# A change to a kernel

A Trainium2 kernel in raw Bass. Each change is traced through the code before it is run; then its result is given, and at the end why.

## The inputs

From the reference program:

~~~python
D_MODEL = 2048
BATCH = 1
SEQ = 256
DEPTH = 1
MIX_WIDTH = D_MODEL
ATTN_WIDTH = MIX_WIDTH // 2
SSM_WIDTH = MIX_WIDTH - ATTN_WIDTH
ATTN_HEAD_DIM = 128
ATTN_HEADS = ATTN_WIDTH // ATTN_HEAD_DIM
MOBA_BLOCK = 256
MOBA_TOPK = 3
Q_CHUNK = 32
SSM_HEAD_DIM = 64
SSM_HEADS = SSM_WIDTH // SSM_HEAD_DIM
SSM_GROUPS = 2
SSM_HEADS_PER_GROUP = SSM_HEADS // SSM_GROUPS
SSM_STATE = 128
SSM_CONV = 4
SSD_CHUNK = 128
XBC_WIDTH = SSM_WIDTH + 2 * SSM_GROUPS * SSM_STATE
IN_COLS = 3 * ATTN_WIDTH + SSM_WIDTH + XBC_WIDTH + SSM_HEADS
SPLIT_POINTS = (ATTN_WIDTH, 2 * ATTN_WIDTH, 3 * ATTN_WIDTH,
                3 * ATTN_WIDTH + SSM_WIDTH, 3 * ATTN_WIDTH + SSM_WIDTH + XBC_WIDTH)
D_FF = 5632
FFN_CONV = 3
EPS = 1e-6
N_META = 16
CONV_W = D_MODEL // 2
N_CONV_GROUPS = 16
CONV_K = 3
RWKV_W = D_MODEL // 2
HEAD_N = 64
N_RWKV_HEADS = RWKV_W // HEAD_N
DECAY_LORA = 96
AAA_LORA = 96
GATE_LORA = 256
FFN_K = 3
RMS_EPS = 1e-6
GN_EPS = 64e-5
DECAY_SCALE = math.exp(-0.5)
def setup_inputs(seed=0):
    out = dict(first_inputs(seed))
    for name, value in second_inputs(seed + 1).items():
        if name != "x":
            out[name + "_2"] = value
    return out
def setup_inputs(seed=0):
    import zlib
    import numpy as np
    out = dict(_drawn_inputs(seed))
    spreads = {}
    factors = {'q_norm_w': 8.0,
     'k_norm_w': 8.0,
     'ssm_norm_w': 3.129,
     'norm2_w': 3.046,
     'ffn_conv_b': 3.011,
     'w_decay_up_2': 126.365,
     'a_up_2': 4.12,
     'a0_2': 3.118,
     'k_k_2': 200.0,
     'k_a_2': 8.184,
     'ln_x_w_2': 200.0,
     'ln_x_b_2': 200.0,
     'meta_tokens_2': 3.142,
     'g_pre_mix_2': 4.021,
     'r_k_2': 7.415,
     'g_post_mix_2': 7.663,
     'g_pre_ffn_2': 5.379,
     'g_post_ffn_2': 7.916,
     'w0_2': 8.0}
    for name, (base, spread) in spreads.items():
        noise = np.random.default_rng([zlib.crc32(name.encode()), seed]).standard_normal(out[name].shape)
        drawn = base * np.exp(spread * noise) if base else spread * noise
        out[name] = __import__('jax').numpy.asarray(drawn.astype(out[name].dtype))
    for name, factor in factors.items():
        out[name] = (out[name] * factor).astype(out[name].dtype)
    return out
~~~

## The kernel

This version passes the check below. Parts that the changes do not touch are left out, as marked.

~~~python
import math
from contextlib import ExitStack
import concourse.bass as bass
from concourse import mybir
ALU = mybir.AluOpType
ACT = mybir.ActivationFunctionType
F32 = mybir.dt.float32
F32R = mybir.dt.float32r
AX_X = mybir.AxisListType.X
P = 128
BIG = 1.0e30
class Semaphores:
# ... lines 13 to 21 left out
    def at(self, name, again=0):
        return self.sem, again * len(self.names) + (self.start + self.names.index(name) + 1)
# ... lines 24 to 37 left out
):
# ... lines 39 to 75 left out
    S = Semaphores(nc)
    landed = [S[f"raw_landed_{j}"] for j in range(NSLOT)]
    rw_pe = [Tally(S[f"rw_tensor_{x}"], "scores l2 l2t tbt l4 l4t p2m l8 p3m ta p4m tk lp pn tv tm akv "
                                        "tr tb um step0 step1 step2") for x in range(2)]
# ... lines 80 to 94 left out
        before = int(name[1]) if what in ("sq", "add", "ss") else HI_NORMS.index(name)
# ... lines 96 to 111 left out
        at = sum(r[1] for r in rows)
# ... lines 113 to 228 left out
    for at, names in enumerate((("l2", "l2t", "l4", "l4t"), ("l8", "lp", "pn", "tt"))):
# ... lines 230 to 292 left out
        table, ends, at, want = [], [], 0, 0
# ... lines 294 to 341 left out
    with nc.Block() as block:
# ... lines 343 to 569 left out
        def _(act):
# ... lines 571 to 897 left out
            hi_group(u + 16)
            low_out(Z_B, c_a0, 8)
            def kk_square(q):
                act.wait_ge(S["kk_scaled"], 2 * q + 2)
                act.activation(scratch(q), M["kk_cur"][:], ACT.Square).then_inc(S["kk_sq"], 1)
            def kk_root(q):
                act.wait_ge(S["kk_max"], q + 1)
                act.activation(scratch(q), scratch(q), ACT.Ln).then_inc(S["kk_root"], 1)
                act.wait_ge(S["kk_root"], 2 * q + 1)
                act.activation(scratch(q), scratch(q), ACT.Exp, scale=-0.5) \
                    .then_inc(S["kk_root"], 1)
            uc = u + 20
            uo = stream.unit0["out2"]
            def decay_exp(dst, src, t, sign):
                act.activation(Z[:, dst, t], Z[:, src, t], ACT.Exp, scale=sign * DECAY) \
                    .then_inc(S["decay_exp"], 1)
            first, others = slice(0, 2), slice(2, RW)
            kk_square(0)
            act.wait_ge(S["decay_prev"], 1)
            decay_exp(Z_A, Z_A, first, -1)
            decay_exp(Z_K, Z_R, first, 1)
            decay_exp(Z_R, Z_R, first, -1)
            hi(uc, 0)
            kk_root(0)
            hi(uc + 1, 1)
            act.dma_start(M["w_low"][:], g_up_2.rearrange("(a p) n -> p a n", p=P)) \
                .then_inc(S["low_landed"], 16)
            act.wait_ge(S["decay_prev"], 2)
            decay_exp(Z_A, Z_A, others, -1)
            hi(uc + 2, 2)
            decay_exp(Z_K, Z_R, others, 1)
            hi(uc + 3, 3)
            decay_exp(Z_R, Z_R, others, -1)
            for n in range(4, BEFORE_LOOP):
                hi(uc + n, n % 4)
            now = [0]
            def until(slot):
                while now[0] < slot:
                    yield
            def gn_square(q):
                act.wait_ge(S["gn_centred"], q + 1)
                act.activation(M["t2"][:], heads(Z_A, q), ACT.Square).then_inc(S["gn_sq"], 1)
            def gn_root(q):
                act.wait_ge(S["gn_used"], q + 1)
                act.activation(M["t2"][:], M["t2"][:], ACT.Ln).then_inc(S["gn_root"], 1)
                act.wait_ge(S["gn_root"], 2 * q + 1)
                act.activation(M["t2"][:], M["t2"][:], ACT.Exp, scale=-0.5) \
                    .then_inc(S["gn_root"], 1)
            def kk_roots():
                for q in range(1, 4):
                    yield from until(K_SQUARE[q])
                    kk_square(q)
                    yield from until(K_ROOT[q])
                    kk_root(q)
            def gn_roots():
                for q in range(3):
                    yield from until(G_BEGIN[q] + 2)
                    gn_square(q)
                    yield from until(G_ROOT[q])
                    gn_root(q)
            def conv_hi(tiles):
                y = y_conv(tiles.start, tiles.stop - tiles.start)
                act.activation(MIX_HI[:, tiles], y[:, :, TC3], ACT.Copy) \
                    .then_inc(S["mix_hi"], 1)
            def first_conv_hi():
                yield from until(LAST_UNIT_0 + 1)
                act.wait_ge(S["cv_done"], 2)
                act.wait_ge(S["unit_used"], uo - 3)
                conv_hi(slice(0, 4))
            side = [kk_roots(), gn_roots(), first_conv_hi()]
            def serve():
                for n, s in HI_SLOT.items():
                    if s == now[0]:
                        hi(uc + n, n % 4)
                for steps in side:
                    next(steps, None)
                now[0] += 1
            def stage(x, i, st):
                pe_at, dve_at, done_at = rw_pe[x].at, rw_dve[x].at, S[f"rw_scalar_{x}"]
                if st == 1:
                    act.wait_ge(*dve_at("l2_out", i))
                    act.activation(M["l2t"][0:RB], four(4, P), ACT.Copy).then_inc(done_at, 1)
                    act.wait_ge(*pe_at("tbt", i))
                    act.activation(M["b_tok"][0:RB], psum[0:RB, 7, 0:256], ACT.Copy) \
                        .then_inc(done_at, 1)
                elif st == 2:
                    act.wait_ge(*dve_at("p2", i))
                    act.activation(M["l4"][0:RB], four(4, 0), ACT.Copy).then_inc(done_at, 1)
                elif st == 3:
                    act.wait_ge(*dve_at("p3", i))
                    act.activation(M["l8"][0:RB], four(4, 0), ACT.Copy).then_inc(done_at, 1)
                    act.activation(M["rhs"][0:RB, :, 0:64],
                                   psum[0:RB, 4, 256:512].rearrange("p (h k) -> p h k", k=64),
                                   ACT.Copy).then_inc(done_at, 1)
                elif st == 5:
                    act.wait_ge(*dve_at("lp", i))
                    act.activation(M["pn"][0:RB], four(4, P), ACT.Copy).then_inc(done_at, 1)
                    act.activation(M["kv_tok"][0:RB, 1], psum[0:RB, 4, 256:512], ACT.Copy) \
                        .then_inc(done_at, 1)
                elif st == 6:
                    act.wait_ge(*dve_at("t", i))
                    act.activation(M["rhs"][0:RB, :, 64:P],
                                   psum[0:RB, 4, P:P + 256].rearrange("p (h k) -> p h k", k=64),
                                   ACT.Copy).then_inc(done_at, 1)
# ... lines 1002 to 1008 stand in the diff
            assert now[0] == N_SLOT
            for n, s in HI_SLOT.items():
                if s >= N_SLOT:
                    hi(uc + n, n % 4)
            act.wait_ge(S["cv_done"], 4)
            conv_hi(slice(4, 8))
            hi(uo + 4, 0)
            hi(uo + 5, 1)
            gn_square(3)
            hi(uo + 6, 2)
            hi(uo + 7, 3)
            act.wait_ge(S["gn_done"], 3)
            act.activation(MIX_HI[:, 8:14], Z[:, Z_A, 0:6, PAD + T0 - LEAD:RT], ACT.Copy) \
                .then_inc(S["mix_hi"], 1)
            hi(uo + 8, 0)
            hi(uo + 9, 1)
            gn_root(3)
            hi(uo + 10, 2)
            hi(uo + 11, 3)
            hi_group(uo + 12)
            act.wait_ge(S["gn_done"], 4)
            act.activation(MIX_HI[:, 14:16], Z[:, Z_A, 6:8, PAD + T0 - LEAD:RT], ACT.Copy) \
                .then_inc(S["mix_hi"], 1)
            go = stream.group0["out2"]
            hi_group(uo + 16)
            for d in range(8):
                if d < 7:
                    hi(uo + 20 + 2 * d, 2 * d % 4)
                    hi(uo + 21 + 2 * d, (2 * d + 1) % 4)
                if d == 1:
                    act.activation(head_par[:, 3:4], ones[:, 0:1], ACT.Sqrt) \
                        .then_inc(S["root_table"], 1)
                mixed, sq, n = M["mixed"], M["squares2"], T3
                if d % 2 == 0 and d < 6:
                    continue
                if d == 7:
                    act.wait_ge(S["last_column"], 2)
                    act.activation(sq[:, 6, 0:n], mixed[:, 14, TC3], ACT.Square) \
                        .then_inc(S["mix_sq"], 1)
                    hi(uo + 34, 2)
                    act.wait_ge(S["evicted"], go + 16)
                    act.activation(sq[:, 7, 0:n], mixed[:, 15, TC3], ACT.Square) \
                        .then_inc(S["mix_sq"], 1)
                    continue
                act.wait_ge(S["evicted"], go + 9 + d)
                if d < 6:
                    t = slice(2 * d - 2, 2 * d + 2)
                    half = sq[:, 0:4, 0:n] if d == 1 else sq[:, 4:8, 0:n]
                    if d == 5:
                        act.wait_ge(S["mix_add"], 1)
                else:
                    t = slice(2 * d, 2 * d + 2)
                    half = sq[:, 2 * d - 8:2 * d - 6, 0:n]
                    act.wait_ge(S["mix_add"], 2)
                act.activation(half, mixed[:, t, TC3], ACT.Square).then_inc(S["mix_sq"], 1)
                act.wait_ge(S["mix_sq"], (d + 1) // 2 if d < 6 else d - 2)
                for k in range(t.start, t.stop):
                    act.activation(mixed[:, k, TC3], mixed[:, k, TC3], ACT.Identity,
                                   scale=col(c_postmix + k)).then_inc(S["mix_scaled"], 1)
            act.wait_ge(*norm_at("n3", "ss", 1))
            act.wait_ge(S["root_table"], 2)
            act.activation(rstd[:, 0:T3], psum[:, 7, 0:T3], ACT.Sqrt, scale=1.0 / D,
                           bias=head_par[:, 5:6]).then_inc(S["post_norm"], 1)
            act.wait_ge(S["mix_sq"], 6)
            for k in (14, 15):
                act.activation(M["mixed"][:, k, TC3], M["mixed"][:, k, TC3], ACT.Identity,
                               scale=col(c_postmix + k)).then_inc(S["mix_scaled"], 1)
            hi(uo + 35, 3)
            u = stream.unit0["ffn2"]
            def tiles_hi(g):
                for k in range(4 * g, 4 * g + 4):
                    act.wait_ge(S["post"], 4 + g if g else k + 1)
                    act.activation(MIX_HI[:, k], resid[:, k, TC3], ACT.Identity,
                                   scale=col(c_preffn + k)).then_inc(S["norm_hi"], 1)
            def pre_square(j):
                if j >= 2:
                    act.wait_ge(S["pre_add"], j - 1)
                half = M["squares2"][:, 0:4] if j == 0 else M["squares2"][:, 4:8]
                if j == 0:
                    act.wait_ge(*norm_at("n3", "ss", 1))
# ... lines 1089 to 1108 left out
        def _(dve):
# ... lines 1110 to 1877 left out
                    yield from until(GE[f"c{q}"] + 1)
                    dve.wait_ge(S["evicted"], gc + LOOP_IN2.index(f"c{q}") + 1)
                    dve.tensor_tensor(gate_c[:, :, TCS], gate_c[:, :, TCS], over(rstd[:, TCS], 1, 2),
                                      ALU.mult).then_inc(S["cv_step"], 1)
                    yield from until(GE[f"h{q}"] + 1)
                    dve.wait_ge(S["evicted"], gc + LOOP_IN2.index(f"h{q}") + 1)
                    yield from conv_taps(q)
            def y_of(q):
                return heads(Z_A, q)[:, :, PAD:RT]
            def gn_centre(q):
                b = 2 if q < 3 else 4
                dve.wait_ge(S["gn_mean"], q + 1)
                dve.scalar_tensor_tensor(out=y_of(q), in0=psum[:, b:b + 2, 0:T2], scalar=-1.0 / 64,
                                         in1=y_of(q), op0=ALU.mult, op1=ALU.add) \
                    .then_inc(S["gn_centred"], 1)
            def gn_variance(q):
                b = 2 if q < 3 else 4
                dve.wait_ge(S["gn_ss"], q + 1)
                dve.tensor_scalar(M["t2"][:], psum[:, b:b + 2, 0:RT], 1.0 / 64, GN_EPS, ALU.mult,
                                  ALU.add).then_inc(S["gn_used"], 1)
            def gn_scale(q):
                dve.wait_ge(S["gn_root"], 2 * q + 2)
                link(dve.tensor_tensor(heads(Z_A, q), heads(Z_A, q), M["t2"][:], ALU.mult))
                yield
                for j in (2 * q, 2 * q + 1):
                    y = Z[:, Z_A, j]
                    link(dve.tensor_scalar(y, y, col(c_lnw + j), col(c_lnb + j), ALU.mult, ALU.add))
                yield
                dve.wait_ge(S["bonus_made"], q + 1)
                link(dve.tensor_tensor(y_of(q), y_of(q), bonus[:, 2 * q:2 * q + 2, PAD:RT], ALU.add))
            def gn_gate(q):
                b = 2 if q < 2 else 6
                dve.wait_ge(S["gate_made"], q + 1)
                dve.tensor_tensor(y_of(q), y_of(q), psum[:, b:b + 2, 0:T2], ALU.mult) \
                    .then_inc(S["gn_done"], 1)
            def group_norms():
                for q in range(3):
                    yield from until(G_BEGIN[q] + 1)
                    gn_centre(q)
                    yield from until(G_BEGIN[q] + 3)
                    gn_variance(q)
                    yield from until(G_ROOT[q] + 1)
                    yield from gn_scale(q)
                    yield
                    if q < 2:
                        gn_gate(q)
            def conv_lo(n, tiles):
                dve.wait_ge(S["mix_hi"], 4 + n)
                y = y_conv(tiles.start, tiles.stop - tiles.start)
                dve.tensor_tensor(MIX_LO[:, tiles], y[:, :, TC3],
                                  MIX_HI[:, tiles].bitcast(F32), ALU.subtract) \
                    .then_inc(S["mix_lo"], 1)
            def first_conv_lo():
                yield from until(LAST_UNIT_0 + 2)
                conv_lo(0, slice(0, 4))
            side = [scan_inputs(), convs(), group_norms(), first_conv_lo()]
            def serve():
                for n, s in LO_SLOT.items():
                    if s == now[0]:
                        lo(uc + n, n % 4)
                if now[0] in GROUP_END and now[0] >= PRE:
                    leave_loop(GROUP_END.index(now[0]))
                for steps in side:
                    for _ in range(3 if now[0] < PRE else 2):
                        next(steps, None)
                if now[0] in GROUP_END and now[0] < PRE:
                    leave_loop(GROUP_END.index(now[0]))
                now[0] += 1
            def stage(x, i, st):
                q, tt = 2 * (i // 3) + x, i % 3
                pe_at, own_at, done_at = rw_pe[x].at, rw_dve[x].at, S[f"rw_vector_{x}"]
                state = M[STATE[x]]
                steps = psum[:, STEP_BANK:STEP_BANK + 3]
                if st == 0:
                    if tt == 0:
                        if i:
                            dve.wait_ge(S[f"rw_end_{x}"], i)
                        dve.memset(state[:], 0.0).then_inc(S[f"rw_s_{x}"], 1)
                    dve.wait_ge(*pe_at("scores", i))
                    masked(x, "ldt", 5, AT_LT, "m_ldt", 0)
# ... lines 1958 to 1963 stand in the diff
                    dve.tensor_tensor(M["p"][0:RB], M["ldt"][0:RB], over(M["ident32"][0:RB], 1, 4),
                                      ALU.add).then_inc(done_at, 1)
                elif st == 1:
                    dve.wait_ge(*pe_at("l2t", i))
                    dve.tensor_copy(M["l2"][0:RB], four(4, 0)).then_inc(done_at, 1)
                elif st == 2:
                    dve.wait_ge(*pe_at("p2m", i))
                    dve.tensor_copy(M["l4t"][0:RB], four(4, P)).then_inc(done_at, 1)
                    dve.tensor_tensor(M["p"][0:RB], four(4, 2 * P), M["p"][0:RB], ALU.add) \
                        .then_inc(done_at, 1)
                elif st == 3:
                    dve.wait_ge(*pe_at("ta", i))
                    dve.wait_ge(*own_at("p2", i))
                    dve.tensor_tensor(M["p"][0:RB], four(4, P), M["p"][0:RB], ALU.add) \
                        .then_inc(done_at, 1)
                elif st == 4:
                    dve.wait_ge(*pe_at("tk", i))
                    dve.wait_ge(*own_at("p3", i))
                    dve.tensor_tensor(M["p"][0:RB], four(4, 0), M["p"][0:RB], ALU.add) \
                        .then_inc(done_at, 1)
                    dve.tensor_copy(M["kv_tok"][0:RB, 0], psum[0:RB, 4, P:P + 256]) \
                        .then_inc(done_at, 1)
                elif st == 5:
                    dve.wait_ge(*pe_at("tv", i))
                    dve.tensor_copy(M["lp"][0:RB], four(4, 0)).then_inc(done_at, 1)
                elif st == 6:
                    dve.wait_ge(*pe_at("akv", i))
                    dve.wait_ge(*rw_act[x].at("pn", i))
                    dve.tensor_tensor(M["tt"][0:RB], four(4, 0), M["pn"][0:RB], ALU.add) \
                        .then_inc(done_at, 1)
                elif st == 7:
                    dve.wait_ge(*pe_at("tb", i))
                    dve.tensor_copy(M["trb"][0:RB], psum[0:RB, 5, 0:AT_TB + 256]) \
                        .then_inc(done_at, 1)
                elif st == 8:
                    dve.wait_ge(*pe_at("um", i))
                    dve.tensor_tensor(
                        ru[:].rearrange("k p (c t) -> k p c t", t=RC),
                        steps[:, :, AT_RU:AT_RU + 64].rearrange("k c (p t) -> k p c t", p=2),
                        heads(Z_R, q)[:, :, RB * tt:RB * tt + RB].rearrange(
                            "k p (c t) -> k p c t", t=RC), ALU.add).then_inc(done_at, 1)
                    dve.tensor_tensor(
                        mt[:], steps[:, :, AT_MT:AT_MT + 128].rearrange("k c (p j) -> k c p j", p=2),
                        over(over(M["ident64"][:], 1, 2), 1, 3), ALU.add).then_inc(done_at, 1)
                else:
                    c = st - 9
                    dve.wait_ge(*pe_at(f"step{c}", i))
                    w = M["wc"][:, 2 * q:2 * q + 2, 3 * tt + c:3 * tt + c + 1]
                    dve.tensor_tensor(
                        state[:],
                        steps[:, c, AT_ST:AT_ST + 128].rearrange("k (p j) -> k p j", p=2),
                        w.to_broadcast([P, 2, 64]), ALU.mult).then_inc(S[f"rw_s_{x}"], 1)
                    if c == 2:
                        dve.tensor_copy(
                            heads(Z_A, q)[:, :, RB * tt:RB * tt + RB].rearrange(
                                "k p (c t) -> k p c t", t=RC),
                            steps[:, :, AT_Y:AT_Y + 64].rearrange("k c (p t) -> k p c t", p=2)) \
                            .then_inc(S[f"rw_end_{x}"], 1)
# ... lines 2022 to 2028 stand in the diff
            assert now[0] == N_SLOT
            for steps in side:
                at_once(steps)
            for n, s in LO_SLOT.items():
                if s >= N_SLOT:
                    lo(uc + n, n % 4)
            mixed = M["mixed"]
            u, g0 = stream.unit0["out2"], stream.group0["out2"]
            conv_lo(1, slice(4, 8))
            gn_centre(3)
            gn_gate(2)
            def out_half(n, next_units):
                i, b = divmod(n, 2)
                leave(u + 4 * i + 3 + b, (g0 + n) % 2, mixed[:, 2 * n:2 * n + 2, TC3], T3,
                      how="copied")
                for k in range(2):
                    lo(next_units + k, 2 * b + k)
            def mixed_lo(n, tiles):
                dve.wait_ge(S["mix_hi"], 4 + n)
                dve.tensor_tensor(MIX_LO[:, 8 + tiles.start:8 + tiles.stop],
                                  Z[:, Z_A, tiles, PAD + T0 - LEAD:RT],
                                  MIX_HI[:, 8 + tiles.start:8 + tiles.stop].bitcast(F32),
                                  ALU.subtract).then_inc(S["mix_lo"], 1)
            out_half(0, u + 4)
            out_half(1, u + 6)
            gn_variance(3)
            mixed_lo(2, slice(0, 6))
            out_half(2, u + 8)
            out_half(3, u + 10)
            at_once(gn_scale(3))
            gn_gate(3)
            out_half(4, u + 12)
            out_half(5, u + 14)
            mixed_lo(3, slice(6, 8))
            out_half(6, u + 16)
            out_half(7, u + 18)
            with dve.Fori(0, 3) as i:
                for b in range(2):
                    leave(u + 4 * i + (18 + 2 * b), (g0 + b) % 2,
                          mixed[:, bass.ds(4 * i + 2 * b, 2), TC3], T3, how="added")
                    for k in range(2):
                        lo(u + 4 * i + (20 + 2 * b + k), 2 * b + k)
            leave(u + 30, g0 % 2, mixed[:, 12:14, TC3], T3, how="added")
            lo(stream.unit0["ffn2"], 0)
            lo(stream.unit0["ffn2"] + 1, 1)
            dve.wait_ge(S["root_table"], 1)
            dve.memset(head_par[:, 5:6], EPS).then_inc(S["root_table"], 1)
            last = 2 * ((g0 + 1) % 2)
            dve.wait_ge(S["last_column"], 1)
            dve.tensor_tensor(mixed[:, 14, TC3], psum[:, last, 0:T3], mixed[:, 14, TC3], ALU.add) \
                .then_inc(S["last_column"], 1)
            dve.wait_ge(S["unit_used"], u + 32)
            dve.tensor_tensor(mixed[:, 15, TC3], psum[:, last + 1, 0:T3], mixed[:, 15, TC3],
                              ALU.add).then_inc(S["evicted"], 1)
            u = stream.unit0["ffn2"]
            lo(u + 2, 2)
            dve.wait_ge(S["post_norm"], 1)
            dve.reciprocal(rstd[:, 0:T3], rstd[:, 0:T3]).then_inc(S["post_norm"], 1)
            dve.wait_ge(S["post_norm"], 2)
            sq = M["squares2"]
            def scaled(g):
                dve.wait_ge(S["mix_scaled"], 4 * g + 4)
                m = mixed[:, 4 * g:4 * g + 4, TC3]
                link(dve.tensor_tensor(m, m, over(rstd[:, 0:T3], 1, 4), ALU.mult))
            def tile_post(k):
                dve.wait_ge(S["mix_scaled"], k + 1)
                m = mixed[:, k, TC3]
                link(dve.tensor_tensor(m, m, rstd[:, 0:T3], ALU.mult))
                dve.tensor_tensor(resid[:, k, TC3], resid[:, k, TC3], m, ALU.add) \
                    .then_inc(S["post"], 1)
            def added(g):
                t = slice(4 * g, 4 * g + 4)
                dve.tensor_tensor(resid[:, t, TC3], resid[:, t, TC3], mixed[:, t, TC3], ALU.add) \
                    .then_inc(S["post"], 1)
            def tiles_lo(g):
                norm_lo("n4", c_preffn, TC3, range(4 * g, 4 * g + 4))
            def pre_add(j):
                dve.wait_ge(S["pre_sq"], j + 1)
                if j > 1:
                    dve.wait_ge(S["pre_add"], j - 1)
# ... lines 2109 to 2138 left out
        def _(pe):
# ... lines 2140 to 2666 left out
            def early(x, i, st, j):
# ... lines 2668 to 2670 left out
                if st == 0:
# ... lines 2672 to 2694 left out
                elif st == 1:
                    pe.wait_ge(*dve_at("rkt", i))
                    if together:
                        pe.wait_ge(*rw_dve[1 - x].at("t", j))
                        pe.wait_ge(*rw_act[1 - x].at("rhs_v", j))
                    each_tile(done, M["ldt"], tile_of("ld"), 4, 0)
                    each_tile(done, M["ld"], tile_of("ldt"), 4, P)
                    turned(done, q, tt, Z_B, 7, 0)
                elif st == 2:
                    pe.wait_ge(*act_at("l2t_out", i))
                    pe.wait_ge(*dve_at("l2_out", i))
                    each_tile(done, M["l2t"], tile_of("l2"), 4, 0)
                    each_tile(done, M["l2"], tile_of("l2t"), 4, P)
                    each_tile(done, M["l2"], tile_of("p"), 4, 2 * P)
                elif st == 3:
                    pe.wait_ge(*act_at("l4_out", i))
                    pe.wait_ge(*dve_at("p2", i))
                    each_tile(done, M["l4t"], tile_of("l4"), 4, 0)
                    each_tile(done, M["l4"], tile_of("p"), 4, P)
                    turned(done, q, tt, Z_A, 4, 256)
                elif st == 4:
                    pe.wait_ge(*act_at("rhs_a", i))
                    pe.wait_ge(*dve_at("p3", i))
                    each_tile(done, M["l8"], tile_of("p"), 4, 0)
                    turned(done, q, tt, Z_K, 4, P)
                else:
                    pe.wait_ge(*dve_at("kv_k", i))
                    if tt == 0:
                        pe.wait_ge(S["v_made"], 2 * q + 2)
                    each_tile(done, M["lo"], tile_of("p"), 4, 0)
                    each_tile(done, M["p"], lambda s, h: M["ident32"][s], 4, P)
                    turned(done, q, tt, Z_V, 4, 256)
            def late(x, i, st, j):
                q, tt = 2 * (i // 3) + x, i % 3
                dve_at, act_at, done = rw_dve[x].at, rw_act[x].at, S[f"rw_tensor_{x}"]
                together = 0 <= j < 6
                if st == 6:
                    pe.wait_ge(*dve_at("lp", i))
                    pe.wait_ge(*act_at("kv_v", i))
                    each_tile(done, M["lp"], tile_of("pn"), 4, 0)
                    each_tile(done, M["akt"], lambda s, h: kv[s, 1, 64 * h:64 * h + 64], 4, P, 64)
                elif st == 7:
                    pe.wait_ge(*dve_at("t", i))
                    if together:
                        pe.wait_ge(*rw_dve[1 - x].at("rkt", j))
                    each_tile(done, M["tt"], tile_of(RBT[x]), 5, 0)
                    each_tile(done, M["tt"], lambda s, h: b_tok[s, 64 * h:64 * h + 64], 5, AT_TB, 64)
                elif st == 8:
                    pe.wait_ge(*dve_at("trb", i))
                    pe.wait_ge(*act_at("rhs_v", i))
                    if together:
                        pe.wait_ge(*rw_act[1 - x].at("b_tok", j))
                    by_head(rhs_part(0), t_rbt, AT_RU, RC, True, True)
                    by_head(rhs_part(0), t_b, AT_MT, 64, False, True).then_inc(done, 1)
                else:
                    c, state = st - 9, M[STATE[x]]
                    if c == 0:
                        pe.wait_ge(*dve_at("mt", i))
                        by_head(t_b, rhs_part(1), AT_ST, 64)
                        by_head(tok(kv, 0), tok(kv, 1), AT_ST, 64)
                    pe.wait_ge(S[f"rw_s_{x}"], 10 * (i // 3) + 1 + 3 * tt + c)
                    if c == 2:
                        by_head(rhs_part(1), t_rbt, AT_Y, RC, chunks=(1,))
                        by_head(tok(kv, 1), tile_of(RKT[x]), AT_Y, RC, chunks=(1,))
                    for p in range(2):
                        for e in range(2):
                            at = AT_Y + RC * p
                            pe.matmul(psum[halfp[e], STEP_BANK + c, at:at + RC], state[halfp[e], p],
                                      ru[halfp[e], p, RC * c:RC * c + RC], start=False, stop=True,
                                      skip_group_check=True)
                    for p in range(2):
                        for e in range(2):
                            at = AT_ST + 64 * p
                            mm = pe.matmul(psum[halfp[e], STEP_BANK + c, at:at + 64],
                                           mt[halfp[e], c, p], state[halfp[e], p], start=False,
                                           stop=True, skip_group_check=True)
                    mm.then_inc(done, 1)
                    if c == 1:
                        by_head(rhs_part(1), t_rbt, AT_Y, RC, chunks=(0, 2))
                        by_head(tok(kv, 1), tile_of(RKT[x]), AT_Y, RC, chunks=(0, 2))
            for _ in range(PRE):
                fill()
            for g in range(STAGES):
# ... lines 2778 to 2787 stand in the diff
            pe.wait_ge(S["evicted"], g0)
            pe.wait_ge(S["gn_used"], 3)
            pe.wait_ge(S["mix_lo"], 4)
            for i in range(4):
                for j in range(2):
                    for b in range(2):
                        if j == 0:
                            bank_free(g0 + 2 * i + b)
                        unit(u + 4 * i + 2 * j + b, 2 * j + b, (g0 + b) % 2, MIX_HI, MIX_LO,
                             4 * j, T3, j == 0, j == 1)
                    if i == 0 and j == 0:
                        gn_gate(2)
                        gn_mean(3)
                        pe.wait_ge(S["mix_lo"], 5)
                if i == 0:
                    gn_gate(3)
                    gn_squares(3)
            pe.wait_ge(S["mix_lo"], 7)
            with pe.Fori(0, 3) as i:
                out_units(u + 4 * i + 16, g0 + 2 * i + 8, (MIX_HI, MIX_LO), T3, 1, g0 % 2)
            half_group(u + 28, g0 + 14, 0, (MIX_HI, MIX_LO), T3, 1, g0 % 2)
            bank_free(g0 + 15)
            for c in range(2):
                for j in range(2):
                    pe.wait_ge(S["lo_done"], u + 31 + j)
                    for r in range(RK):
                        out_ = psum[:, 2 * ((g0 + 1) % 2) + c, 0:T3]
                        at = 256 * r + P * c
                        wh, wl = w_hi[:, 2 + j, at:at + P], w_lo[:, 2 + j, at:at + P]
                        k = 8 + 4 * j + r
                        xh, xl = MIX_HI[:, k], MIX_LO[:, k]
                        pe.matmul(out_, wh, xh, start=j == 0 and r == 0, stop=False)
                        pe.matmul(out_, wh, xl, start=False, stop=False)
                        mm = pe.matmul(out_, wl, xh, start=False, stop=j == 1 and r == RK - 1)
                    if c == 1:
                        mm.then_inc(S["unit_used"], 1)
                if c == 0:
                    mm.then_inc(S["last_column"], 1)
            pe.wait_ge(S["mix_add"], 4)
            pe.matmul(psum[:, 7, 0:T3], ones[:], ss_part[:, 0:T3], start=True, stop=False)
            for k in range(4, 8):
                pe.wait_ge(S["mix_sq"], max(4, k - 1))
                mm = pe.matmul(psum[:, 7, 0:T3], ones[:], M["squares2"][:, k, 0:T3], start=False,
                               stop=k == 7)
            mm.then_inc(S["norm_ss"], 1)
            for _ in range(WARM):
                pe.matmul(psum[:, 6, 0:P], ones[:], ident[:], start=True, stop=True)
            ffn("ffn2", "n4", T3, (MIX_HI, MIX_LO), True)
_INS = [
    "x", "norm1_w", "w_in", "q_norm_w", "k_norm_w", "ssm_conv_w", "ssm_conv_b", "dt_bias", "a_log",
    "d_skip", "ssm_norm_w", "w_out", "norm2_w", "w_up", "ffn_conv_w", "ffn_conv_b", "w_down",
    "meta_tokens_2", "g_pre_mix_2", "w_in_2", "conv_w_2", "mu_rwkv_2", "w_decay_up_2", "w0_2",
    "a_up_2", "a0_2", "g_up_2", "k_k_2", "k_a_2", "r_k_2", "ln_x_w_2", "ln_x_b_2", "w_out_2",
    "g_post_mix_2", "g_pre_ffn_2", "w_gate_up_2", "conv_ffn_2", "w_down_2", "g_post_ffn_2",
]
def kernel(**inputs):
    import numpy as np
    from concourse import bacc
    from concourse.bass_utils import run_bass_kernel_spmd
    nc = bacc.Bacc("TRN2", target_bir_lowering=False, num_devices=1)
    arrays, args = {}, []
    for name in _INS:
        a = np.ascontiguousarray(inputs[name])
        arrays[f"in_{name}"] = a
        args.append(nc.dram_tensor(f"in_{name}", a.shape, mybir.dt.from_np(a.dtype),
                                   kind="ExternalInput").ap())
    x = arrays["in_x"]
    out = nc.dram_tensor("out_x", x.shape, mybir.dt.from_np(x.dtype), kind="ExternalOutput").ap()
    two_blocks(nc, *args, out)
    got = run_bass_kernel_spmd(nc, [arrays], core_ids=[0])
    return got.results[0]["out_x"]
~~~

## The check

Each version is built for the chip and then run in the instruction-level simulator with its race detector on. The run must end, and the outputs must be finite and agree with the reference within bounds. A version can fail by a data race, a semaphore race, a deadlock, NaN or inf, wrong values, a read of memory that it has not written, or a refusal by the build. The simulator fills memory that was never written with NaN and refuses most reads of bytes that still belong to an earlier tile.

## Change 1, to the kernel above

~~~diff
--- before.py
+++ after.py
@@ -1002,7 +1002,7 @@
             for _ in range(PRE):
                 serve()
             for g in range(STAGES):
-                for x in ((1, 0) if g % 12 < 6 else (0, 1)):
+                for x in ((0, 1) if g % 12 < 6 else (1, 0)):
                     if 0 <= g - 6 * x < 72:
                         stage(x, *divmod(g - 6 * x, 12))
                 serve()
@@ -1958,6 +1958,9 @@
                     masked(x, "ld", 5, AT_L, "m_ld")
                     masked(x, "lo", 5, AT_L, "m_lo")
                     masked(x, RBT[x], 5, AT_LT, "m_r", 1)
+                    j = i if x else i - 1
+                    if j >= 0:
+                        dve.wait_ge(*rw_pe[1 - x].at("akv", j))
                     masked(x, "akt", 5, AT_KA, "m_a", 0)
                     masked(x, RKT[x], 5, AT_KA, "m_r", 1)
                     dve.wait_ge(*own_at("ldt", i))
@@ -2022,7 +2025,7 @@
             for _ in range(PRE):
                 serve()
             for g in range(STAGES):
-                for x in ((1, 0) if g % 12 < 6 else (0, 1)):
+                for x in ((0, 1) if g % 12 < 6 else (1, 0)):
                     if 0 <= g - 6 * x < 72:
                         stage(x, *divmod(g - 6 * x, 12))
                 serve()
@@ -2778,10 +2781,10 @@
                 x = g // 6 % 2
                 i, st = divmod(g - 6 * x, 12)
                 j, st_late = divmod(g - 6 * (1 - x), 12)
+                if 0 <= i < 6:
+                    early(x, i, st, j)
                 if 0 <= j < 6:
                     late(1 - x, j, st_late, i)
-                if 0 <= i < 6:
-                    early(x, i, st, j)
                 fill()
             assert now[0] == N_SLOT
             u, g0 = stream.unit0["out2"], stream.group0["out2"]
~~~

### Trace

1. Hunks.
 - ACT loop: inside one g, the order of streams flips, so the early stream (st 0..5) goes before the late one (st 6..11).
 - DVE stage 0: adds a wait on `rw_pe[1 - x].at("akv", j)` before `masked(x, "akt", ...)`, with j = i for x=1 and i-1 for x=0.
 - DVE loop: same flip.
 - PE loop: `early(x, i, st, j)` now precedes `late(1 - x, j, st_late, i)`.
 Shared things touched, among others: `akt`, `b_tok`, `kv_tok`, `rhs`, `tt`, `lp`, PSUM banks 4, 5, 7 and the step banks.

2. Does the added wait name the right trip? At g=0, x=0, i=0, so j=-1 and it is skipped. At g=6, x=1, i=0, j=0: stream 0 is at st 6 of tile 0, which increments akv. At g=12, x=0, i=1, j=0: stream 1 has 12-6=6, tile 0, st 6. At g=66, x=1, i=5, j=5: stream 0 at 66 = 12*5+6. Each names the late stage of the same g.

3. Can that wait hang? PE late st 6 waits `lp` and `kv_v`, both from st 5 at g-1, which DVE and ACT issue before their g work. PE early st 0 stands in front; its lines 2672 to 2694 are left out, and nothing printed makes it need the late DVE stage 6. DVE has scores, then akv, neither needing anything later on DVE. No cycle is visible.

4. Does the wait cover `akt`? PE late st 6 reads `M["akt"]` in the akv product, and DVE now overwrites it only after akv completes. That overwrite is ordered.

5. Same g, bank 4: early st 1 writes banks 4 and 7 and waits `t` and `rhs_v` of the other stream, both from g-1. Late st 6 writes bank 4 after `lp` and `kv_v`. Bank 5: late st 7 waits the early stream's `rkt`, made at g-1. Late st 8 waits `b_tok` of the early stream at g-1. These PSUM handovers carry explicit waits and survive the flip.

6. SBUF `b_tok` at early st 1 / late st 7. ACT writes `M["b_tok"][0:RB]` with no index by stream, after `pe_at("tbt", i)` and `dve_at("l2_out", i)`. PE late st 7 reads `b_tok[s, 64 * h:64 * h + 64]` in the tb product, also without a stream index. Take g=7: stream 1 has i=0, st=1; stream 0 has j=0, st_late=7. Formerly PE issued stream 0's tr and tb, then stream 1's l2, l2t and tbt. The Trainium skill's TensorE page says matmuls complete in program order, so tbt of stream 1 proved that tb of stream 0 had read `b_tok`.

7. With the new order, PE issues stream 1's l2, l2t and tbt, then stream 0's tr and tb. Could another wait hold ACT? ACT's two waits are stream 1's `l2_out` and `tbt`. `l2_out` comes from DVE `tensor_copy(M["l2"]...)`, which waits only stream 1's l2t and, in the flipped DVE loop, stands before stage 7's wait on tb. ACT's own flipped loop puts the copy in the first place of g=7. No chain runs from stream 0's tb to the ACT write. On the other side, PE late st 7 waits `t` and `rkt`, neither of which follows the ACT write. The write of stream 1's tokens and the read of stream 0's tokens are unordered. At g=13 the same holds with roles exchanged (stream 0 tile 1 against stream 1 tile 0), and so on to g=67.

8. `kv_tok` part 1. ACT st 5 writes `M["kv_tok"][0:RB, 1]` after DVE `lp`, which waits PE tv. PE late st 11 reads `tok(kv, 1)` when c == 2. At g=11, stream 1 st 5 now precedes stream 0 st 11 on PE, so tv no longer proves that read done. A second race of the same form. Part 0 is read at st 9 (c == 0), at g-1 relative to DVE's write at st 4, so tk still follows it.

9. `rhs` columns 0:64: ACT writes them at early st 3 after `p3`, which follows PE ta; their reader is late st 8, issued at g-1, so in-order completion still covers it. `lo` and `p` at DVE st 0: their last reader is the other stream's st 5 at g-1, proved by tv, which DVE st 5 waited. `tt` is written at st 6 and read at st 7 of one stream, six slots from the other's. Semaphore counts per stream keep their order, since each stream's own stages remain in sequence.

10. Weighing. The build sees legal instructions and the added wait closes `akt`. The flip removes the PE order that guarded `b_tok`, from g=7 on, and `kv_tok` part 1, from g=11 on. Overwritten tokens could also give wrong values, but the unordered write and read come first under the race detector. The forecast is a data race on `b_tok` between the ACT copy of the early stream and the PE tb product of the late one.

Verdict before the run: it fails with a data race (chance of passing: 4 in 100).

### Result

The version failed with a data race.

~~~text
RaceCondition: Single-core race (core 0)
WRITE(b_tok) without proper synchronization with prior op READ(b_tok) which is PE instruction #10734, but this WRITE is only synchronized with PE instructions through #10721.
Prior Instruction I-12559 :  PE Matmult out=[dt.float32@psum_set+2688:[[4096, 32], [1, 64]]] in=[dt.float32@b_tok_set:[[256, 32], [1, 64]], dt.float32@gap_lo_set+4128:[[5120, 32], [1, 32]]] start_tensor_calc=True stop_tensor_calc=True tile_size=(32, 32) tile_position=(0, 0) 
Current Instruction I-2656 : ACT Activation wait:S[rw_tensor_1]>=4 out=[dt.float32@b_tok_set:[[256, 96], [1, 256]]] in=[dt.float32@psum_set+3584:[[4096, 96], [1, 256]], 0, 1, 0] func=ActivationFunctionType.Copy  update:S[rw_scalar_1]++1
~~~

## Trying a fix

Step 7 found this: PE #10734 is stream 0's first `tb` product, while ACT's `S[rw_tensor_1]>=4` proves only stream 1's `tbt`, #10721. ACT must also await the other stream's `tb`; step 8's `kv_tok` needs `step2` likewise. Both waits keep the flip.

~~~diff
--- before.py
+++ after.py
@@ -975,8 +975,11 @@
             def stage(x, i, st):
                 pe_at, dve_at, done_at = rw_pe[x].at, rw_dve[x].at, S[f"rw_scalar_{x}"]
+                j = i if x else i - 1
                 if st == 1:
                     act.wait_ge(*dve_at("l2_out", i))
                     act.activation(M["l2t"][0:RB], four(4, P), ACT.Copy).then_inc(done_at, 1)
                     act.wait_ge(*pe_at("tbt", i))
+                    if j >= 0:
+                        act.wait_ge(*rw_pe[1 - x].at("tb", j))
                     act.activation(M["b_tok"][0:RB], psum[0:RB, 7, 0:256], ACT.Copy) \
                         .then_inc(done_at, 1)
@@ -993,4 +996,6 @@
                     act.wait_ge(*dve_at("lp", i))
                     act.activation(M["pn"][0:RB], four(4, P), ACT.Copy).then_inc(done_at, 1)
+                    if j >= 0:
+                        act.wait_ge(*rw_pe[1 - x].at("step2", j))
                     act.activation(M["kv_tok"][0:RB, 1], psum[0:RB, 4, 256:512], ACT.Copy) \
                         .then_inc(done_at, 1)
~~~

Both ACT copies now follow the last PE read by the other stream; `step2` also covers the reads trailing `step1`. The new risk is deadlock, but PE late stage 7 waits only for `t` and `rkt`, and stage 11 only for the state count, all made in the preceding slot. Stages 8 and 6 await the copies one slot later. Left-out score waits could still hide a fault, so a pass is likely, not certain. Chance of passing: 88 in 100.

The patched version passed the check.

The run confirms that the patched version passes the check; it was not run on a chip. The patch cures the fault and keeps the whole flip. It gives up the overlap of the `b_tok` copy with the other stream's `tr` and `tb`, and of the `kv_tok` copy with `step2`. No run tested either wait alone, so the need for the second rests on the code. That the read is the "first" `tb` product rests on the unprinted `each_tile`.

## Why change 1 failed

Engines run in parallel, and the skill's overview calls unsynchronised access to one memory a real hazard; of PE's own work, a wait on PE covers only what PE issued up to the awaited increment. In the passing kernel `late` stood before `early`, so in-order matmul completion (TensorE page) let the `tbt` and `tv` waits cover the reads too. A chip could multiply stream 0's `tt` by stream 1's tokens (not run).

The trace in hindsight. The forecast was right. Steps 6 and 7 decided it and hold: the message gives the pair that they name. Step 8's second race, on `kv_tok` part 1, was never reported by a run: the failing version stopped at `b_tok`, and the patched version also orders the other buffer with its `step2` wait. The pass settles step 3's doubt about a hang from the added `akv` wait, since that wait is kept, and shows that `akt` and the handovers of steps 5 and 9 satisfy the checker in the patched version, with its two more waits. Step 3 leaned on left-out lines of PE's stage 0, and steps 8 and 9 on the unprinted definitions of `tok` and `rhs_part`.

To carry over. When two blocks on one in-order engine are swapped, list each buffer that the block now later reads or writes and that another engine accesses too, where at least one of the two writes or both use one PSUM bank and quadrant. Then check that an access on the other engine that must come after waits, directly or through a chain, on the increment of that read or write or of a later compute instruction or explicit drain on its engine, and not only on one from the block that now comes first. Check as well whether the block that now comes first relied on a wait in the other block.
